# Rescheduling of a Strassen-type f16 matmul kernel: early x loads and turns, placement of the in-place weight differences, and the step order of the final row group

A Trainium2 kernel in Tile, reviewed for correctness before it was run.

## The reference

~~~python
import numpy as np
def setup_inputs():
    B, S, D = 8, 2048, 2048
    return {
        "x": np.random.randn(B, S, D).astype(np.float32),
        "w": np.random.randn(D, D).astype(np.float32),
    }
def reference(x, w):
    cs = np.cumsum(x, axis=1)
    diff = cs - np.concatenate([np.zeros((cs.shape[0], 1, cs.shape[2]), dtype=np.float32), cs[:, :-1, :]], axis=1)
    return np.matmul(diff, w).astype(np.float32)
import numpy as _np_drawn
_drawn = setup_inputs
def setup_inputs():
    _np_drawn.random.seed(236103818)
    return _drawn()
~~~

## The kernel before

This version passed the check below.

~~~python
from contextlib import ExitStack
import concourse.bass as bass
import concourse.tile as tile
from concourse import bass_isa, bass_utils, mybir
from concourse._compat import with_exitstack
from concourse.bass import ds, ts
@with_exitstack
def kernel_body(
    ctx: ExitStack,
    tc: tile.TileContext,
    x: bass.AP,
    w: bass.AP,
    out: bass.AP,
):
    nc = tc.nc
    P = 128
    B, S, D = x.shape
    M = B * S
    K = D
    N = D
    KO = K // P
    KH = KO // 2
    NH = N // 2
    NB = 512
    f16 = mybir.dt.float16
    bf16 = mybir.dt.bfloat16
    f32 = mybir.dt.float32
    ADD = mybir.AluOpType.add
    SUB = mybir.AluOpType.subtract
    MUL = mybir.AluOpType.mult
    MAX = mybir.AluOpType.max
    AX = mybir.AxisListType
    COPY = mybir.ActivationFunctionType.Copy
    ABS = mybir.ActivationFunctionType.Abs
    TOP = 2048.0
    ROW = 4000.0
    TINY = 1e-34
    EARLY = 3
    PLAIN = EARLY + 1
    KQ = KO // 4
    x2 = x.rearrange("b s d -> (b s) d")
    out2 = out.rearrange("b s d -> (b s) d")
    const = ctx.enter_context(tc.tile_pool(name="const", bufs=1))
    W = [const.tile([P, 4 * NH], f32, name=f"W{k}") for k in range(KH)]
    whole = [t.rearrange("p (a h n) -> p a h n", a=2, h=2) for t in W]
    pieces = [
        t.bitcast(f16).rearrange("p (i n j c) -> p i j n c", i=4, j=2, c=NB) for t in W
    ]
    B11, T1, B12, T2, B21, T3, B22, T4 = (
        [p[:, i // 2, i % 2] for p in pieces] for i in range(8)
    )
    wmax = const.tile([P, 2 * KO], f32, name="wmax")
    wred = const.tile([P, 1], f32, name="wred")
    uw = const.tile([P, 1], f32, name="uw")
    uinv = const.tile([P, 1], f32, name="uinv")
    fin = ctx.enter_context(tc.tile_pool(name="fin", bufs=2))
    small = ctx.enter_context(tc.tile_pool(name="small", bufs=6))
    xtpool = ctx.enter_context(tc.tile_pool(name="xT", bufs=2))
    psum = ctx.enter_context(tc.tile_pool(name="ps", bufs=1, space=bass.MemoryType.PSUM))
    def bank(i):
        return psum.tile([P, NB], f32, name=f"b{i}")
    def bring(t):
        xf = fin.tile([P, K], f32, name="fin")
        return xf, nc.sync.dma_start(xf, x2[ds(t * P, P), :])
    def measure(xf, waste):
        m = small.tile([P, 1], f32, name="m")
        return m, nc.scalar.activation(
            waste.bitcast(f16), xf, ABS, scale=1.0 / ROW, accum_out=m
        )
    def invert(m):
        s = small.tile([P, 1], f32, name="s")
        nc.vector.tensor_scalar(m, m, TINY, None, MAX)
        return s, nc.vector.reciprocal(s, m)
    def narrow(xf, s):
        xh = xf.bitcast(f16)[:, :K]
        return xh, nc.scalar.activation(xh, xf, COPY, scale=s)
    def place(t):
        if t % 2 == 0:
            return [xtpool.tile([P, KO, P], f16, name="xT")]
        return [xtpool.tile([P, KH, P], f16, name=f"xT{h}") for h in range(2)]
    def turn_over(xT, xh):
        n = K // len(xT)
        return [
            nc.sync.dma_start_transpose(a, xh[:, ds(i * n, n)])
            for i, a in enumerate(xT)
        ][-1]
    def prepare(t, waste, xf=None):
        if xf is None:
            xf, _ = bring(t)
        else:
            nc.sync.dma_start(xf, x2[ds(t * P, P), :])
        m, _ = measure(xf, waste)
        s, _ = invert(m)
        xh, _ = narrow(xf, s)
        xT = place(t)
        turn_over(xT, xh)
        return m, xT
    with tc.tile_pool(name="ring", bufs=7) as ring, tc.tile_pool(
        name="o", bufs=6
    ) as opool, tc.tile_pool(name="first", bufs=1) as first:
        eye = first.tile([P, P], bf16, name="eye")
        number = [first.tile([P, P], f32, name=f"number{i}") for i in range(3)]
        nc.vector.memset(number[0], 1.0)
        nc.vector.tensor_tensor_scan(
            number[1], number[0], number[0], 0.0, MUL, ADD
        )
        nc.vector.transpose(number[2], number[1])
        for i in range(0, P, 32):
            own = ds(i, 32)
            nc.vector.tensor_scalar(
                eye[own, :],
                number[1][own, :],
                number[2][own, i : i + 1],
                None,
                mybir.AluOpType.is_equal,
            )
        xP = first.tile([P, EARLY, KO, P], bf16, name="xP")
        def resting(q, r):
            return whole[KH - 1 - q][:, r // 2, 1, ds(r % 2 * NB, NB)]
        def load_x(q):
            for r in range(EARLY):
                nc.sync.dma_start(
                    resting(q, r), x2[ds(r * P, P), ds(q * KQ * P, KQ * P)]
                )
        def turn(t, xf, i):
            v = bank(6 + i % 2).bitcast(bf16)[:, :NB]
            xb = ring.tile([P, NB], bf16, name="xb", bufs=3)
            nc.vector.tensor_copy(xb, xf)
            for kk in range(KQ):
                at = ds(kk * P, P)
                nc.tensor.transpose(v[:, at], xb[:, at], eye)
            t = t.rearrange("p k m -> p (k m)")
            if i % 2 == 0:
                nc.scalar.copy(t, v)
            else:
                nc.vector.tensor_copy(t, v)
        def turn_x(q):
            for r in range(EARLY):
                turn(xP[:, r, ds(q * KQ, KQ), :], resting(q, r), q * EARLY + r)
        wb = {}
        def fetch(h, ko):
            wt = whole[ko % KH][:, ko // KH, h, :]
            nc.sync.dma_start(wt, w[ds(ko * P, P), ds(h * NH, NH)])
        def taken(h, ko):
            wt = whole[ko % KH][:, ko // KH, h, :]
            i = h * KO + ko
            b = wb[h, ko] = ring.tile([P, NH], bf16, name="wb")
            nc.scalar.copy(b, wt)
            engine = nc.vector
            engine.tensor_reduce(
                wmax[:, i : i + 1], wt, AX.X, MAX, apply_absolute_value=True
            )
        def plain(h, r, ko):
            for n in range(NH // NB):
                nc.tensor.matmul(
                    ps[r][n],
                    xP[:, r, ko, :],
                    wb[h, ko][:, ds(n * NB, NB)],
                    start=(ko == 0),
                    stop=(ko == KO - 1),
                )
        def put(c, rows, columns):
            nc.gpsimd.dma_start(out2[rows, columns], c)
        def plain_out(h, r):
            for n in range(2):
                if h == 0:
                    c = opool.tile([P, NB], f32, name="o")
                else:
                    c = ring.tile([P, NH], bf16, name="wb").bitcast(f32)
                if r % 2 == 0:
                    nc.scalar.copy(c, ps[r][n])
                else:
                    nc.vector.tensor_copy(c, ps[r][n])
                done.append((c, ds(r * P, P), ds(h * NH + n * NB, NB)))
        load_x(0)
        done = []
        for h in range(2):
            ps = [[bank(2 * r + n) for n in range(2)] for r in range(EARLY)]
            for ko in range(KO - KQ):
                if h == 0 and ko % KQ == 2:
                    load_x(ko // KQ + 1)
                fetch(h, ko)
                if h == 0 and ko % KQ == 0 and ko == 0:
                    turn_x(0)
                taken(h, ko)
                for r in range(EARLY):
                    plain(h, r, ko)
                if h == 0 and ko % KQ == 2:
                    turn_x(ko // KQ + 1)
            for ko in range(KO - KQ, KO):
                fetch(h, ko)
            if h == 1:
                late, _ = bring(EARLY)
            for ko in range(KO - KQ, KO):
                taken(h, ko)
            if h == 1:
                late_x = first.tile([P, KO, P], bf16, name="late")
                for q in range(4):
                    turn(late_x[:, ds(q * KQ, KQ), :], late[:, ds(q * NB, NB)], q)
                nc.vector.tensor_reduce(wred, wmax, AX.X, MAX)
                last = nc.gpsimd.partition_all_reduce(uw, wred, P, bass_isa.ReduceOp.max)
                nc.vector.tensor_scalar(uw, uw, TINY, 1.0 / TOP, MAX, MUL)
                nc.vector.reciprocal(uinv, uw)
                with tc.issue_after(last.ins):
                    for c, rows, columns in done:
                        put(c, rows, columns)
                done = []
            for r in range(EARLY):
                for ko in range(KO - KQ, KO):
                    plain(h, r, ko)
                plain_out(h, r)
        for c, rows, columns in done:
            put(c, rows, columns)
        def block(dst, a, h, k, engine):
            src = whole[k][:, a, h, :].rearrange("p (n c) -> p n c", c=NB)
            if engine is nc.vector:
                nc.vector.tensor_scalar(dst[k], src, uinv, None, MUL)
            else:
                nc.scalar.activation(dst[k], src, COPY, scale=uinv)
        def less(dst, p, q):
            for k in range(KH):
                nc.vector.tensor_tensor(dst[k], p[k], q[k], SUB)
        there = xP.rearrange("p r k m -> p (r k m)")
        waste = there[:, 2 * K :]
        got = {}
        got[PLAIN] = prepare(PLAIN, waste)
        for k in range(KH):
            block(B11, 0, 0, k, nc.vector if k % 2 else nc.scalar)
            block(B12, 0, 1, k, nc.vector)
        got[PLAIN + 1] = prepare(PLAIN + 1, waste, there[:, : 2 * K].bitcast(f32))
        for k in range(KH):
            block(B21, 1, 0, k, nc.vector)
        got[PLAIN + 2] = prepare(PLAIN + 2, waste)
        for k in range(KH):
            block(B22, 1, 1, k, nc.vector if k < 5 else nc.scalar)
        V, X = ([bank(i + n) for n in range(2)] for i in (6, 0))
        for a in range(2):
            for h in range(2):
                for k in range(KH):
                    for n in range(NH // NB):
                        nc.tensor.matmul(
                            (V, X)[h][n],
                            late_x[:, a * KH + k, :],
                            ((B11, B12), (B21, B22))[a][h][k][:, n, :],
                            start=(a == 0 and k == 0),
                            stop=(a == 1 and k == KH - 1),
                        )
        rows = ds(EARLY * P, P)
        for h in range(2):
            for n in range(2):
                c = opool.tile([P, NB], f32, name="o")
                nc.scalar.activation(c, (V, X)[h][n], COPY, scale=uw)
                put(c, rows, ds(h * NH + n * NB, NB))
        less(T1, B12, B11)
    class Part:
        def __init__(self, ap):
            self.all = ap
        def __getitem__(self, k):
            return self.all[:, k // 4, ds(k % 4 * P, P)]
        def half(self, n):
            return Quarter(self.all[:, n, :])
    class Quarter:
        def __init__(self, ap):
            self.all = ap
        def __getitem__(self, k):
            return self.all[:, ds(k * P, P)]
    S1, S2, S4g, S4h, S0 = (Part(B12[j]) for j in range(5))
    inpool = ctx.enter_context(tc.tile_pool(name="inner", bufs=1))
    inner = inpool.tile([P, 30, NB], f16, name="inner")
    spare = [inner[:, j, :] for j in range(30)]
    spare += [B12[k][:, n, :] for k in range(5, KH) for n in range(2)]
    def quarters(b):
        return *([spare.pop() for _ in range(4)] for _ in range(3)), *(
            [t[:, n, :] for t in b[4 * a : 4 * a + 4]] for a in range(2) for n in range(2)
        )
    in2, in3, in4 = quarters(B21), quarters(B22), quarters(T4)
    cpool = ctx.enter_context(tc.tile_pool(name="C", bufs=1))
    def product(ps, a, b, first):
        for k in range(KH):
            for n in range(NH // NB):
                nc.tensor.matmul(
                    ps[n],
                    a[k],
                    b[k][:, n, :],
                    start=(first and k == 0),
                    stop=(k == KH - 1),
                    skip_group_check=True,
                )
    def product_in(ps, a, b, first):
        for k in range(4):
            nc.tensor.matmul(
                ps, a[k], b[k], start=(first and k == 0), stop=(k == 3), skip_group_check=True
            )
    last = {}
    def after(engine, ask):
        if engine in last:
            with tc.issue_after(last[engine].ins):
                said = ask()
        else:
            said = ask()
        last[engine] = said[-1] if isinstance(said, tuple) else said
        return said
    def both(ps):
        return ps.unsqueeze(1).to_broadcast([P, 2, NB])
    def halves(c):
        return c.rearrange("p (n c) -> p n c", c=NB)
    def pieces_of(dst, ps):
        if isinstance(ps, list):
            return [(dst[:, ds(n * NB, NB)], ps[n]) for n in range(2)]
        return [(dst, ps)]
    def keep(dst, ps, scale):
        for c, p in pieces_of(dst, ps):
            after("act", lambda: nc.scalar.activation(c, p, COPY, scale=scale))
    def add(dst, ps, scale):
        for c, p in pieces_of(dst, ps):
            after(
                "dve", lambda: nc.vector.scalar_tensor_tensor(c, p, scale, c, MUL, ADD)
            )
    def put(c, t, h):
        after(
            "sp", lambda: nc.sync.dma_start(out2[ds(t * P, P), ds(h * NH, NH)], c)
        )
    def total(dst, p, q, op):
        after("dve", lambda: nc.vector.tensor_tensor(dst.all, p.all, q.all, op))
    def less(dst, p, q):
        for k in range(len(dst)):
            after("dve", lambda: nc.vector.tensor_tensor(dst[k], p[k], q[k], SUB))
    def less_in(Q1, Q2, Q4, t11, t12, t21, t22):
        less(Q1, t12, t11)
        less(Q2, t22, Q1)
        less(Q4, t21, Q2)
    def less_in3(Q1, Q2, Q4, t11, t12, t21, t22):
        less(t12, t22, t12)
    def new_c(slot):
        return cpool.tile([P, NH], f32, name=f"c{slot}")
    END = M // P
    came = {}
    units = {}
    def fetch_x(t):
        if t < END:
            came[t], _ = after("sp", lambda: bring(t))
    def weigh(t, slot):
        if t < END:
            xf = came.pop(t)
            m, _ = after("act", lambda: measure(xf, new_c(slot)))
            got[t] = m, None, xf
    def weigh_in(t, ps):
        if t < END:
            xf = came.pop(t)
            m = small.tile([P, 1], f32, name="m")
            m4 = small.tile([P, 4], f32, name="m4")
            for i in range(4):
                at = ds(i * NB, NB)
                after(
                    "act",
                    lambda: nc.scalar.activation(
                        ps[i % 2],
                        xf[:, at],
                        ABS,
                        scale=1.0 / ROW,
                        accum_out=m4[:, i : i + 1],
                    ),
                )
            after("dve", lambda: nc.vector.tensor_reduce(m, m4, AX.X, ADD))
            got[t] = m, None, xf
    def scale_of(t):
        if t < END:
            m, _, xf = got[t]
            s, _ = after("dve", lambda: invert(m))
            came[t] = xf, s
    def ready(t):
        if t < END:
            if t not in came:
                scale_of(t)
            xf, s = came[t]
            xh, _ = after("act", lambda: narrow(xf, s))
            came[t] = xh
    def turn(t):
        if t < END:
            xT, xh = place(t), came[t]
            got[t] = got[t][0], xT
            after("sp", lambda: turn_over(xT, xh))
    def unit(t):
        u = small.tile([P, 1], f32, name="u")
        after("dve", lambda: nc.vector.tensor_scalar(u, got[t][0], uw, None, MUL))
        return u
    def parts(t):
        xT = got[t][1]
        if len(xT) == 1:
            xT = xT[0][:, :KH, :], xT[0][:, KH:, :]
        return [Part(a.rearrange("p (n k) m -> p n (k m)", n=2)) for a in xT]
    def sums_in(a, b, first, second):
        a11, a12, a21, a22 = a.half(0), a.half(1), b.half(0), b.half(1)
        s1, s2, s3, s4 = (p.half(n) for p in (first, second) for n in range(2))
        def half_one():
            total(s1, a21, a22, ADD)
            total(s2, s1, a11, SUB)
        def half_two():
            total(s3, a11, a21, SUB)
            total(s4, a12, s2, SUB)
        return half_one, half_two, (a11, a12, a22, s1, s2, s3, s4)
    def inner_product(A, Q, banks, Cg, Ch, ug, uh, between=None):
        a11, a12, a22, s1, s2, s3, s4 = A
        Q1, Q2, Q4, t11, Q3, t21, t22 = Q
        q, e, y, z = banks
        product_in(q, a11, t11, True)
        add(Cg[:, :NB], q, ug)
        product_in(y, a12, t21, True)
        add(Cg[:, :NB], y, ug)
        if between:
            between(0)
        product_in(e, s1, Q1, True)
        product_in(q, s2, Q2, False)
        add(Cg[:, NB:], q, ug)
        if between:
            between(1)
        product_in(z, s4, t22, True)
        add(Cg[:, NB:], z, ug)
        add(Cg[:, NB:], e, ug)
        product_in(y, a22, Q4, True)
        add(Ch[:, :NB], y, uh)
        add(Ch[:, NB:], e, uh)
        if between:
            between(2)
        product_in(q, s3, Q3, False)
        add(halves(Ch), both(q), uh)
    def sums(t0, S4=None):
        A11, A12 = parts(t0)
        A21, A22 = parts(t0 + 1)
        total(S1, A21, A22, ADD)
        total(S2, S1, A11, SUB)
        total(A21, A11, A21, SUB)
        if S4:
            total(S4, A12, S2, SUB)
        return A21
    def group_plain(g, X, Y, Z, V, a, b, c, d):
        h = g + 2
        ug, uh = unit(g), unit(h)
        A11g, A12g = parts(g)
        A11h, A12h = parts(h)
        A21g, A22g = parts(g + 1)
        product(X, A11g, B11, True)
        C11g = new_c(a)
        keep(C11g, X, ug)
        product(V, A12g, B21, True)
        less(T2, B22, T1)
        less(T3[:2], B22[:2], B12[:2])
        total(S1, A21g, A22g, ADD)
        total(S2, S1, A11g, SUB)
        product(Y, A11h, B11, True)
        C11h = new_c(b)
        keep(C11h, Y, uh)
        weigh(h + 1, d)
        scale_of(h + 1)
        add(C11g, V, ug)
        total(A21g, A11g, A21g, SUB)
        put(C11g, g, 0)
        ready(h + 1)
        turn(h + 1)
        fetch_x(h + 4)
        less(T3[2:], B22[2:], B12[2:])
        product(Z, A12h, B21, True)
        add(C11h, Z, uh)
        put(C11h, h, 0)
        vg, vh = unit(g + 1), unit(h + 1)
        total(S4g, A12g, S2, SUB)
        less(T4, B21, T2)
        product(X, S2, T2, False)
        C12g = new_c(c)
        keep(C12g, X, ug)
        weigh(g + 4, d)
        scale_of(g + 4)
        product(Z, S1, T1, True)
        C22 = new_c(d)
        keep(C22, Z, vg)
        ready(g + 4)
        turn(g + 4)
        fetch_x(g + 5)
        product(X, A21g, T3, False)
        add(C22, X, vg)
        put(C22, g + 1, 1)
        A22h = parts(h + 1)[1]
        S3h = sums(h, S4h)
        product(Z, S4g, B22, False)
        add(C12g, Z, ug)
        put(C12g, g, 1)
        product(X, A22g, T4, False)
        C21 = new_c(b)
        keep(C21, X, vg)
        put(C21, g + 1, 0)
        weigh(h + 4, a)
        scale_of(h + 4)
        product(Y, S2, T2, False)
        C12h = new_c(a)
        keep(C12h, Y, uh)
        ready(h + 4)
        turn(h + 4)
        fetch_x(h + 5)
        less_in(*in2)
        less_in3(*in2)
        product(Z, S1, T1, True)
        C22 = new_c(d)
        keep(C22, Z, vh)
        weigh(g + 5, b)
        scale_of(g + 5)
        product(Y, S3h, T3, False)
        add(C22, Y, vh)
        put(C22, h + 1, 1)
        ready(g + 5)
        turn(g + 5)
        product(Z, S4h, B22, False)
        add(C12h, Z, uh)
        put(C12h, h, 1)
        fetch_x(g + 8)
        less_in(*in3)
        product(Y, A22h, T4, False)
        C21 = new_c(c)
        keep(C21, Y, vh)
        put(C21, h + 1, 0)
    def group(g, X, Y, Z, V, a, b, c, d):
        h = g + 2
        second = g == PLAIN + 4
        A11g, A12g = parts(g)
        A11h, A12h = parts(h)
        A21g, A22g = parts(g + 1)
        banks = V + Z
        q, e, y, z = banks
        if second:
            product(X, A11g, B11, True)
            units[g], units[h] = unit(g), unit(h)
        u = ug, uh = units.pop(g), units.pop(h)
        C11g = new_c(a)
        keep(C11g, X, ug)
        S3g = sums(g, S4g)
        if second:
            weigh(h + 1, c)
            ready(h + 1)
            less_in3(*in3)
            less_in(*in4)
            less_in3(*in4)
        turn(h + 1)
        fetch_x(h + 4)
        product(Y, A11h, B11, True)
        C11h = new_c(b)
        keep(C11h, Y, uh)
        weigh_in(g + 4, V)
        scale_of(g + 4)
        vg, vh = unit(g + 1), unit(h + 1)
        A21h, A22h = parts(h + 1)
        product(X, S2, T2, False)
        C12g = new_c(c)
        keep(C12g, X, ug)
        one, two, A2 = sums_in(A12g, A12h, S4h, S0)
        one()
        two()
        product(Z, S1, T1, True)
        C22 = new_c(d)
        keep(C22, Z, vg)
        add(C12g, Z, ug)
        total(S1, A21h, A22h, ADD)
        total(A21h, A11h, A21h, SUB)
        total(S2, S1, A11h, SUB)
        S3h = A21h
        product(X, S3g, T3, False)
        add(C22, X, vg)
        put(C22, g + 1, 1)
        ready(g + 4)
        def between_2(i):
            if i == 0:
                turn(g + 4)
            if i == 1:
                weigh(h + 4, d)
            if i == 2:
                put(C11g, g, 0)
                fetch_x(g + 5)
                ready(h + 4)
        inner_product(A2, in2, banks, C11g, C11h, *u, between_2)
        total(S4h, A12h, S2, SUB)
        turn(h + 4)
        put(C11h, h, 0)
        fetch_x(h + 5)
        one, two, A3 = sums_in(S4g, S4h, S0, S3g)
        one()
        two()
        product(Y, S2, T2, False)
        C12h = new_c(d)
        keep(C12h, Y, uh)
        product(Z, S1, T1, True)
        C22 = new_c(a)
        keep(C22, Z, vh)
        add(C12h, Z, uh)
        weigh(g + 5, b)
        one, two, A4 = sums_in(A22g, A22h, S1, S2)
        def between_3(i):
            if i == 2:
                put(C12g, g, 1)
                scale_of(g + 5)
                ready(g + 5)
        inner_product(A3, in3, banks, C12g, C12h, *u, between_3)
        put(C12h, h, 1)
        one()
        two()
        product(Y, S3h, T3, False)
        add(C22, Y, vh)
        put(C22, h + 1, 1)
        a11, a12, a22, s1, s2, s3, s4 = A4
        Q1, Q2, Q4, t11, Q3, t21, t22 = in4
        C21g, C21h = new_c(b), new_c(c)
        product_in(X[0], a12, t21, False)
        product_in(q, a11, t11, True)
        product_in(X[1], s4, t22, False)
        keep(C21g, X, vg)
        turn(g + 5)
        fetch_x(g + 8)
        add(C21g[:, :NB], q, vg)
        product_in(e, s1, Q1, True)
        add(C21g[:, NB:], e, vg)
        product_in(Y[0], a22, Q4, False)
        keep(C21h, Y, vh)
        product_in(q, s2, Q2, False)
        add(C21g[:, NB:], q, vg)
        put(C21g, g + 1, 0)
        weigh(h + 5, d)
        if g + 4 < END:
            product(X, parts(g + 4)[0], B11, True)
        add(C21h[:, NB:], e, vh)
        product_in(q, s3, Q3, False)
        scale_of(h + 5)
        for t in (g + 4, h + 4) if g + 4 < END else ():
            units[t] = unit(t)
        add(halves(C21h), both(q), vh)
        put(C21h, h + 1, 0)
        ready(h + 5)
    fetch_x(PLAIN + 3)
    fetch_x(PLAIN + 4)
    banks = [bank(i) for i in range(8)]
    banks = [banks[i : i + 2] for i in range(0, 8, 2)]
    slots = 0, 1, 2, 3
    for g in range(PLAIN, END, 4):
        (group_plain if g == PLAIN else group)(g, *banks, *slots)
        a, b, c, d = slots
        slots = (b, d, a, c) if g == PLAIN else (a, d, b, c)
_INS = ['x', 'w']
_OUTS = [((8, 2048, 2048), 'float32')]
def kernel(**inputs):
    import numpy as _np
    import concourse.bacc as _bacc
    import concourse.tile as _tile
    from concourse import mybir as _mybir
    from concourse.bass_utils import run_bass_kernel_spmd as _run
    nc = _bacc.Bacc("TRN2", target_bir_lowering=False, num_devices=1)
    arrays, args = {}, []
    for name in _INS:
        a = _np.ascontiguousarray(inputs[name])
        if a.dtype.kind in "iu":
            a = a.astype(_np.int64)
        arrays[f"in_{name}_dram"] = a
        args.append(nc.dram_tensor(f"in_{name}_dram", a.shape, _mybir.dt.from_np(a.dtype), kind="ExternalInput").ap())
    for i, (shape, dtype) in enumerate(_OUTS):
        dt = _mybir.dt.from_np(_np.dtype(dtype))
        args.append(nc.dram_tensor(f"out_{i}_dram", shape, dt, kind="ExternalOutput").ap())
    with _tile.TileContext(nc) as tc:
        kernel_body(tc, *args)
    r = _run(nc, [arrays], core_ids=[0])
    got = tuple(r.results[0][f"out_{i}_dram"] for i in range(len(_OUTS)))
    return got[0]
~~~

## The change

The change moves work to where the engines have room without altering the arithmetic. The last three quarters of the early x rows are loaded together at the fifth weight step and turned over in that step and the next two. The in-place differences for the second and third inner products move behind the first inner product of the second group. In the last row group, which has no successor to prepare, the products that finish C22 and C21 run before the inner product for C12, on a rotated set of PSUM banks and with a different C slot.

~~~diff
--- before.py
+++ after.py
@@ -176,18 +176,19 @@
         done = []
         for h in range(2):
             ps = [[bank(2 * r + n) for n in range(2)] for r in range(EARLY)]
             for ko in range(KO - KQ):
-                if h == 0 and ko % KQ == 2:
-                    load_x(ko // KQ + 1)
+                if h == 0 and ko == KQ:
+                    for q in range(1, 4):
+                        load_x(q)
                 fetch(h, ko)
-                if h == 0 and ko % KQ == 0 and ko == 0:
+                if h == 0 and ko == 0:
                     turn_x(0)
+                if h == 0 and KQ <= ko < KQ + 3:
+                    turn_x(ko - KQ + 1)
                 taken(h, ko)
                 for r in range(EARLY):
                     plain(h, r, ko)
-                if h == 0 and ko % KQ == 2:
-                    turn_x(ko // KQ + 1)
             for ko in range(KO - KQ, KO):
                 fetch(h, ko)
             if h == 1:
                 late, _ = bring(EARLY)
@@ -534,11 +535,9 @@
         S3g = sums(g, S4g)
         if second:
             weigh(h + 1, c)
             ready(h + 1)
-            less_in3(*in3)
             less_in(*in4)
-            less_in3(*in4)
         turn(h + 1)
         fetch_x(h + 4)
         product(Y, A11h, B11, True)
         C11h = new_c(b)
@@ -574,8 +573,11 @@
                 put(C11g, g, 0)
                 fetch_x(g + 5)
                 ready(h + 4)
         inner_product(A2, in2, banks, C11g, C11h, *u, between_2)
+        if second:
+            less_in3(*in3)
+            less_in3(*in4)
         total(S4h, A12h, S2, SUB)
         turn(h + 4)
         put(C11h, h, 0)
         fetch_x(h + 5)
@@ -595,43 +597,55 @@
             if i == 2:
                 put(C12g, g, 1)
                 scale_of(g + 5)
                 ready(g + 5)
-        inner_product(A3, in3, banks, C12g, C12h, *u, between_3)
-        put(C12h, h, 1)
-        one()
-        two()
-        product(Y, S3h, T3, False)
-        add(C22, Y, vh)
-        put(C22, h + 1, 1)
-        a11, a12, a22, s1, s2, s3, s4 = A4
-        Q1, Q2, Q4, t11, Q3, t21, t22 = in4
-        C21g, C21h = new_c(b), new_c(c)
-        product_in(X[0], a12, t21, False)
-        product_in(q, a11, t11, True)
-        product_in(X[1], s4, t22, False)
-        keep(C21g, X, vg)
-        turn(g + 5)
-        fetch_x(g + 8)
-        add(C21g[:, :NB], q, vg)
-        product_in(e, s1, Q1, True)
-        add(C21g[:, NB:], e, vg)
-        product_in(Y[0], a22, Q4, False)
-        keep(C21h, Y, vh)
-        product_in(q, s2, Q2, False)
-        add(C21g[:, NB:], q, vg)
-        put(C21g, g + 1, 0)
-        weigh(h + 5, d)
+        def seven():
+            product(Y, S3h, T3, False)
+            add(C22, Y, vh)
+            put(C22, h + 1, 1)
+        def four():
+            a11, a12, a22, s1, s2, s3, s4 = A4
+            Q1, Q2, Q4, t11, Q3, t21, t22 = in4
+            C21g, C21h = new_c(b), new_c(c if g + 4 < END else a)
+            product_in(X[0], a12, t21, False)
+            product_in(q, a11, t11, True)
+            product_in(X[1], s4, t22, False)
+            keep(C21g, X, vg)
+            turn(g + 5)
+            fetch_x(g + 8)
+            add(C21g[:, :NB], q, vg)
+            product_in(e, s1, Q1, True)
+            add(C21g[:, NB:], e, vg)
+            product_in(Y[0], a22, Q4, False)
+            keep(C21h, Y, vh)
+            product_in(q, s2, Q2, False)
+            add(C21g[:, NB:], q, vg)
+            put(C21g, g + 1, 0)
+            weigh(h + 5, d)
+            if g + 4 < END:
+                product(X, parts(g + 4)[0], B11, True)
+            add(C21h[:, NB:], e, vh)
+            product_in(q, s3, Q3, False)
+            scale_of(h + 5)
+            for t in (g + 4, h + 4) if g + 4 < END else ():
+                units[t] = unit(t)
+            add(halves(C21h), both(q), vh)
+            put(C21h, h + 1, 0)
+            ready(h + 5)
         if g + 4 < END:
-            product(X, parts(g + 4)[0], B11, True)
-        add(C21h[:, NB:], e, vh)
-        product_in(q, s3, Q3, False)
-        scale_of(h + 5)
-        for t in (g + 4, h + 4) if g + 4 < END else ():
-            units[t] = unit(t)
-        add(halves(C21h), both(q), vh)
-        put(C21h, h + 1, 0)
-        ready(h + 5)
+            inner_product(A3, in3, banks, C12g, C12h, *u, between_3)
+            put(C12h, h, 1)
+            one()
+            two()
+            seven()
+            four()
+        else:
+            one()
+            two()
+            seven()
+            four()
+            inner_product(A3, in3, Z + V, C12g, C12h, *u, between_3)
+            put(C12h, h, 1)
     fetch_x(PLAIN + 3)
     fetch_x(PLAIN + 4)
     banks = [bank(i) for i in range(8)]
     banks = [banks[i : i + 2] for i in range(0, 8, 2)]
~~~

## The check

The check is the build for the chip, then a run in the instruction-level simulator with its race detector on. The run must end, and the outputs must be finite and agree with the reference within bounds. The ways it can end:

A. it passes
B. a data race: two accesses to the same memory (SBUF, PSUM or DRAM) that nothing orders, a PSUM bank conflict among them
C. a semaphore race: a wait that different increments can meet, or an increment or clear that is not ordered with a wait and can change what the wait sees
D. deadlock or hang: instructions wait on each other for ever, whether the build finds the cycle, the simulator stops, or the run times out
E. NaN or inf turns up in an output or on the way
F. wrong values: finite, but they differ from the reference by more than the check allows
G. a read of memory that was never written or still holds another tile's data, or an access out of bounds
H. the build refuses the kernel: no space, an operand or instruction that the hardware rules do not allow, or a check of the builder such as low-precision accumulation
I. the chip stops the program with an error

## The review, before the run

**Early x.** `load_x(1..3)` now runs at `ko == KQ`, which is 4. `turn_x(ko - KQ + 1)` then runs at ko = 4, 5, 6, for quarters 1, 2, 3.
- `plain` reads `xP[:, r, ko, :]`. Quarter 1 is first needed at ko = 4 and is turned earlier in that same trip. Quarter 2 is needed at ko = 8 and quarter 3 at ko = 12. All four quarters are written before their first read.
- `resting` lies in the h = 1 halves of W7, W6, W5 and W4. `fetch(0, ko)` writes only h = 0 halves. `fetch(1, ko)` comes in the next pass, after every turn in program order, so Tile orders it.
- The turns use banks 6 and 7 and `ps` uses banks 0 to 5. `xb` has three slots, each freed by its transposes. Those do not depend on `wb`, so no slot cycle arises. The cost is at most a PE stall at ko = 4.

**Moved `less_in3`.** It overwrites t12 with t22 − t12.
- `less_in(*in3)` ran in `group_plain`, and `less_in(*in4)` still precedes `less_in3(*in4)`. Both therefore read the original t12.
- The last whole-block readers of B22 and T4 are in `group_plain`.
- `inner_product(A2, in2, …)` touches only B21 and its differences. `in3` is first read by A3 and `in4` by `four()`, both later. Each block is modified only once, at g = 8.

**Groups with a successor.** The calls keep their old order: inner A3, `put(C12h)`, `one`, `two`, `seven`, `four`. The closures run at once, when `C22` is the h tile, `one`/`two` are A4's, and `q`, `e` are `banks[0:2]`. No closure assigns a name it needs from `group`.

**Last group (g = 124, h = 126).** This is the place that deserves the least trust, because A3 now runs after `four`.
- *Operands.* A3 reads S4g, S4h, S0 and S3g. A4's `one`/`two` write S1 and S2, whose last readers, `product(Y, S2, T2, False)` and `product(Z, S1, T1, True)`, come earlier. No `turn` happens, since every t ≥ 128, so S3g's xT slot survives.
- *C slots.* C12g holds c and C12h holds d until the end. `weigh(g + 5, b)` and `weigh(h + 5, d)` skip their bodies, including `new_c`. C21g takes b, whose C11h was put earlier. C21h would collide with the live C12g in c, and `new_c(c if g + 4 < END else a)` avoids that. Slot a holds C22 of row tile h + 1, and its put is in `seven`.
- *Slot cycle.* `keep(C21h, Y, vh)` waits for that put. The put waits for `add(C22, Y, vh)`, which waits for `product(Y, S3h, T3, False)`. All are earlier in the act, dve, sp and PE order, so the chain closes without a cycle.
- *PSUM.* `four` uses b6 and b7 plus X and Y. `Z + V` makes q = b4, e = b5, y = b6, z = b7. Z's P5 was consumed by `keep(C22, Z, vh)` and `add(C12h, Z, uh)`. The first matmul into each of the four banks has start set. The Trainium skill's page "PSUM — Partial Sum Buffer" says such a matmul clears the written bits and overwrites, so old sums do not leak. Only q continues with `first` False, and nothing else enters b4 in between. Reads of b6 and b7 by `four`'s adds precede their reuse and are tracked per bank.
- *Accumulators.* Y is complete in `seven` before `four` adds into Y[0]. X holds the g sum and is not restarted, because the `g + 4 < END` product is skipped.
- *Output.* `put(C12g, g, 1)` in `between_3(2)` follows all five of A3's adds into C12g. `put(C12h, h, 1)` follows the last add. Every output block is stored once.
- *Scales.* ug, uh, vg and vh stay live. No new `u` tile is allocated, so the six slots suffice.

**Numerics.** Products, scales and dtypes are the same. Within each C tile the terms are added in the same order.

Chances: A 93%, B 1%, C 0.5%, D 2.5%, E 0.5%, F 1%, G 0.5%, H 0.8%, I 0.2%.
Forecast: A

## The result

The version passed the check.

## An earlier try

An earlier version of this change deadlocked:

~~~text
DeadlockException: Deadlock detected!
Tile c2_11664 (needed by I-11689, InstActivation from kernel.py::314) is waiting for a slot of tag 'c2' (without tag= or offset=, a tile's tag is its name) of pool 'C' (bufs=1); all of that tag's slots are held by c2_11507.
If the tiles on a line above must be live at the same time, raise bufs= for their tag or give some of them another tag.
  line 676, in kernel: with _tile.TileContext(nc) as tc:
~~~

From that version to this one:

~~~diff
--- before.py
+++ after.py
@@ -181,13 +181,13 @@
                     for q in range(1, 4):
                         load_x(q)
                 fetch(h, ko)
-                if h == 0 and ko % KQ == 0 and ko == 0:
+                if h == 0 and ko == 0:
                     turn_x(0)
+                if h == 0 and KQ <= ko < KQ + 3:
+                    turn_x(ko - KQ + 1)
                 taken(h, ko)
                 for r in range(EARLY):
                     plain(h, r, ko)
-                if h == 0 and ko % KQ == 2:
-                    turn_x(ko // KQ + 1)
             for ko in range(KO - KQ, KO):
                 fetch(h, ko)
             if h == 1:
@@ -605,7 +605,7 @@
         def four():
             a11, a12, a22, s1, s2, s3, s4 = A4
             Q1, Q2, Q4, t11, Q3, t21, t22 = in4
-            C21g, C21h = new_c(b), new_c(c)
+            C21g, C21h = new_c(b), new_c(c if g + 4 < END else a)
             product_in(X[0], a12, t21, False)
             product_in(q, a11, t11, True)
             product_in(X[1], s4, t22, False)
~~~

## Which parts matter

Each of these was run through the same check:

- the change without its part at lines 180 to 185 (from `if h == 0 and ko % KQ == 2:`) of the kernel before: read memory that it had not written, or went out of bounds ("RuntimeError: Attempt to read data for sbuf tensor xP_102 (id: 22) accessed memory that's uninitialized")
- the change without its part at lines 188 to 189 (from `if h == 0 and ko % KQ == 2:`) of the kernel before: read memory that it had not written, or went out of bounds ("RuntimeError: Attempt to read data for sbuf tensor W6_64 (id: 12) accessed memory that's uninitialized")
- the change without its part at lines 538 to 540 (from `less_in3(*in3)`) of the kernel before: gave wrong values ("output 0 (8, 2048, 2048): relative error 1.527e+00 (under 2e-2 is asked for); farthest at (6, 854, 1290): 840.08349609375 for 44.52232360839844")

## Why

**The slot of C21h in the last group.** The earlier try decides this. The loop `range(PLAIN, END, 4)` runs from g = 4 to 124. After g = 4 the slots are (1, 3, 0, 2), and `slots = (b, d, a, c) if g == PLAIN else (a, d, b, c)` then repeats with period three. g = 124 is 29 trips after g = 8, so its a, b, c, d are 1, 0, 2, 3, and c names tag `c2`.

In that try the holder comes first in code order: `C12g = new_c(c)`, first written by `keep(C12g, X, ug)`. The waiter comes later, in `four`: `C21h`, also `new_c(c)`, first written by `keep(C21h, Y, vh)`. The message names an InstActivation waiting for `c2`, which fits that `keep`.

C12g is let go only after the adds of `inner_product(A3, ...)` and `put(C12g, g, 1)`. In the last group these now stand after `four`. `after` chains the dve work in code order, so A3's adds follow `add(C21h[:, NB:], e, vh)`, which needs the waiting `keep`. With `bufs=1` nothing can move.

`new_c(c if g + 4 < END else a)` breaks the circle. Slot a holds the C22 of row tile h + 1, and `put(C22, h + 1, 1)` in `seven` precedes `four`. Groups with a successor keep A3 before `four`, so c is free for them.

**Early x.** Load, turn and use must come in that order for each quarter. At ko = 4 all three remaining quarters are loaded. `turn_x(ko - KQ + 1)` turns them at ko = 4, 5 and 6, and `plain` first needs them at 4, 8 and 12.

Both left-out runs confirm it. Keeping the old lines 180 to 185 while the old turns are gone leaves quarters 1 to 3 of `xP` unwritten, and the tool names `xP_102`. Keeping the old lines 188 to 189 calls `turn_x(1)` at ko = 2. That reads `whole[6]` two trips before its load, and the tool names `W6_64`. The earlier try had this same old turn beside the new load. The build deadlock came first, so that fault was not seen there.

**In-place differences.** `less_in3` replaces t12 by t22 − t12, so a second call restores t12 up to f16 rounding. Leaving out the removal at lines 538 to 540 made both calls run at g = 8, and Q3 became t12 again.

The farthest wrong value fits. Row 6·2048 + 854 = 13142 lies in tile 102, which is h for g = 100. Column 1290 is in the right half, so the element belongs to C12h, which A3 builds with `product_in(q, s3, Q3, False)`. In this version each call runs once, after `less_in` has read the old t12 and before A3 and `four` read Q3.

**PSUM in the last group.** A3 gets `Z + V`, so q, e, y, z are b4, b5, b6, b7. Z was read out by `keep(C22, Z, vh)` and `add(C12h, Z, uh)`. `four` reads b6 and b7 before A3 writes them. The first product into each bank has `first` true.

**Operands of the delayed A3.** It reads S4g, S4h, S0 and S3g. A4's `one` and `two` write S1 and S2. The group's `turn(h + 1)`, with t = 127, takes the other of the two odd-tile slots, as it did before the change. The later `turn` calls have t ≥ END and do nothing, so no new tile displaces S3g.

**Not settled.** A3 with the old `banks` in the last group, and running A3 after `four` in every group, were not run. Nor was any place for `less_in3` other than the old and the new one.

## On a chip

The pass shows no time, so whether the moved loads, differences and last inner product fill idle engine time is open; nothing shown measures it. By the Trainium skill's page "PSUM — Partial Sum Buffer", a PSUM collision on the chip raises an error and can leave wrong data, so the hand-over of b4 to b7 in the last group also relies on the generated waits holding there.

## The review in hindsight

The forecast was right. The deciding step was the slot count in the last group: "C21h would collide with the live C12g in c, and `new_c(c if g + 4 < END else a)` avoids that". The earlier try failed at just that collision. The review also followed the replacement slot to its release through `put(C22, h + 1, 1)`, which is what shows that slot a is free in time.

Two further steps are borne out by the left-out runs. The trip-by-trip placing of loads and turns matches the two uninitialised reads. "Each block is modified only once, at g = 8" is the property whose loss gave wrong values. No step in the review is contradicted by a run. One sentence is too wide: "No `turn` happens, since every t ≥ 128" passes over `turn(h + 1)`, which runs with t = 127. It holds from `turn(g + 4)` on, and the conclusion that S3g's slot survives stands.

## What to carry to other kernels

When work that ends a tile's life is moved later, list every tile that takes the same tag in between and find the release of its holder in the new order; with one slot, a first write placed before the old tile's last read and store can deadlock. When a load is moved, check that no consumer is left ahead of it: check load, conversion and first use for each trip number. An in-place difference must run exactly once: when it is moved, check that the old call is gone.
